# Hybrid gated recurrence and retention layer with Strassen-Winograd projections and gated output

A Trainium2 kernel in Tile, and a series of changes to it. Each change is traced through the code, then its result is given.

The kernel normalises and modulates 2048 tokens in two superblocks of 1024, and forms each projection quad after the first from seven Strassen-Winograd block products of float32r high and low parts. TensorE work goes through `InOrder`, which keeps matmuls and transposes in program order, and the products accumulate in the PSUM tags `x0`, `x1` and `v`. The results feed a gated recurrence and a retention that run as background generators: `burst` steps each one and steps again those that yielded "mid". VectorE, ScalarE and GpSimd do the elementwise work, and intermediate blocks travel through DRAM tiles, mostly on the `nc.sync` queue. Tile orders accesses by recorded dependencies and by tag slots, among them 28 of `A`, 4 of `tp`, 5 of `r` and 3 of `bw`.

## The inputs

The reference program's inputs, by name, type and shape:

~~~text
x: float32 [1, 2048, 1024]
c: float32 [1, 1024]
norm_g: float32 [1, 1024]
w_ada: float32 [1, 1024, 3072]
b_ada: float32 [1, 3072]
w_in: float32 [1, 1024, 9216]
hg_lb_logits: float32 [2, 1024]
hg_norm_g: float32 [1, 1024]
ret_norm_g: float32 [1, 1024]
w_out: float32 [1, 1024, 1024]
final_g: float32 [1024]
~~~

## The kernel

This version passes the check below. Parts that the changes do not touch are left out, as marked.

~~~python
from contextlib import ExitStack, contextmanager
from itertools import chain
import concourse.bass as bass
import concourse.tile as tile
from concourse import mybir
from concourse.masks import make_identity
from concourse._compat import with_exitstack
F32 = mybir.dt.float32
F32R = mybir.dt.float32r
I32 = mybir.dt.int32
U8 = mybir.dt.uint8
AF = mybir.ActivationFunctionType
ALU = mybir.AluOpType
AX = mybir.AxisListType
PSUM = bass.MemoryType.PSUM
DRAM = bass.MemoryType.DRAM
EPS = 1e-6
D = 1024
L = 2048
P = 128
KT = D // P
H = 8
NP = H // 2
SB = 1024
NSB = L // SB
BLK = 512
NBLK = SB // BLK
CH = SB // P
NA = 28
NBW = 3
NR = 5
NCC = 5
NTP = 4
NQP = 3
NVH = 2
GAP = 8.0
FIRST = 2
ORDER = """a0 v0 b0 v1 a1 b1 v2 a2 A0 B0 v3 a3 A1 B1 v4 b2 a4 A2 B2 v5 a5 A3 B3 v6 b3 a6 A4 B4 v7 a7 A5 B5 B6 A6 B7 A7"""
def all_quads():
    return [(sb, x[0], int(x[1])) for sb in range(NSB) for x in ORDER.split()]
QUADS = all_quads()
NQ = len(QUADS)
def product_order():
    made = [(5, 1), (3, 1), (6, 1)]
    for i in range(1, NQ):
        n = i + 1
        made += [(2, n), (7, i), (1, n), (5, n), (4, i), (3, n), (6, n)] if n < NQ else [(7, i), (4, i)]
    return made
@with_exitstack
def tile_hybrid(ctx: ExitStack, tc: tile.TileContext, a: dict, out: bass.AP):
    nc = tc.nc
    V, S, G = nc.vector, nc.scalar, nc.gpsimd
    class InOrder:
        def matmul(self, **kw):
            return tc.keep_in_program_order(nc.tensor.matmul(**kw))
        def transpose(self, **kw):
            return tc.keep_in_program_order(nc.tensor.transpose(**kw))
    PE = InOrder()
    cpool = ctx.enter_context(tc.tile_pool(name="cpool", bufs=1))
    apool = ctx.enter_context(tc.tile_pool(name="apool", bufs=1))
    wpool = ctx.enter_context(tc.tile_pool(name="wpool", bufs=1))
    upool = ctx.enter_context(tc.tile_pool(name="upool", bufs=1))
    dpool = ctx.enter_context(tc.tile_pool(name="dpool", bufs=1, space=DRAM))
    pp = ctx.enter_context(tc.tile_pool(name="pp", bufs=1, space=PSUM))
    small = {"o": 2, "lv": 1, "x0": 1, "x1": 1, "v": 1}
    def bank(name, tag):
        return pp.tile([P, 512], F32, name=name, tag=tag, bufs=small[tag])
    def tmp(name, cols=512):
        return upool.tile([P, cols], F32, name=name, tag="tp", bufs=NTP)
    def dram(name, shape):
        return dpool.tile(shape, F32, name=name, tag=name)
    def const(name, shape, src, dt=F32):
        t = cpool.tile(shape, dt, name=name, tag=name)
        nc.sync.dma_start(out=t, in_=src)
        return t
    lates = []
    def const_(name, shape, src, dt=F32):
        t = cpool.tile(shape, dt, name=name, tag=name)
        lates.append((t, src))
        return t
    NC = 4 * NBLK
    msk = cpool.tile([P, 4, NC, 16], U8, name="msk", tag="msk")
    dmsk = cpool.tile([P, NC, 2], U8, name="dmsk", tag="dmsk")
    def late_consts():
        m32 = upool.tile([P, 512], I32, name="m32", tag="tp", bufs=NTP)
        nc.sync.dma_start(out=m32[:, 0:66], in_=a["msk"])
        G.tensor_copy(
            out=msk, in_=m32[:, 0:64].rearrange("p (l t) -> p l t", l=4).unsqueeze(2).broadcast_to([P, 4, NC, 16])
        )
        G.tensor_copy(out=dmsk, in_=m32[:, 64:66].unsqueeze(1).broadcast_to([P, NC, 2]))
        for t, src in lates:
            nc.sync.dma_start(out=t, in_=src)
        V.tensor_scalar(out=epsx, in0=epsx, scalar1=float(P), scalar2=None, op0=ALU.mult)
        V.tensor_scalar(out=gnt, in0=gnt, scalar1=float(P) ** 0.5, scalar2=None, op0=ALU.mult)
    ident = cpool.tile([P, P], F32, name="ident", tag="ident")
    make_identity(nc, ident)
    mhalf = cpool.tile([P, 1], F32, name="mhalf", tag="mhalf")
    V.memset(mhalf, -0.5)
    ones = cpool.tile([P, P], F32, name="ones", tag="ones")
# ... lines 100 to 103 left out
    for t in range(8):
# ... lines 105 to 107 left out
        xrows.append(pool.tile([P, n], F32, name=f"xrow{t}", tag=tag, bufs=bufs)[:, 0:1024])
    def load_rows(t):
        nc.sync.dma_start(out=xrows[t], in_=a["x"][t * P : (t + 1) * P, :])
# ... lines 111 to 115 left out
    lb = cpool.tile([P, H], F32, name="lb", tag="lb")
    omlb = cpool.tile([P, H], F32, name="omlb", tag="omlb")
    nomlb = cpool.tile([P, H], F32, name="nomlb", tag="nomlb")
    sc = cpool.tile([P, KT], F32, name="sc", tag="sc")
# ... lines 120 to 122 left out
    def lower_bounds():
        lbt = tmp("lbt", 4 * H)
        V.tensor_tensor(out=lbt[:, 0:H], in0=lg[:, 0:H], in1=lg[:, H : 2 * H], op=ALU.max)
        V.tensor_tensor(out=lbt[:, H : 2 * H], in0=lg[:, 0:H], in1=lbt[:, 0:H], op=ALU.subtract)
        V.tensor_tensor(out=lbt[:, 2 * H : 3 * H], in0=lg[:, H : 2 * H], in1=lbt[:, 0:H], op=ALU.subtract)
        S.activation(out=lbt[:, H : 3 * H], in_=lbt[:, H : 3 * H], func=AF.Exp)
        V.tensor_tensor(out=lbt[:, 3 * H : 4 * H], in0=lbt[:, H : 2 * H], in1=lbt[:, 2 * H : 3 * H], op=ALU.add)
        V.reciprocal(lbt[:, 3 * H : 4 * H], lbt[:, 3 * H : 4 * H])
        V.tensor_tensor(out=lb, in0=lbt[:, H : 2 * H], in1=lbt[:, 3 * H : 4 * H], op=ALU.mult)
        V.tensor_scalar(out=omlb, in0=lb, scalar1=-1.0, scalar2=1.0, op0=ALU.mult, op1=ALU.add)
        V.tensor_scalar(out=nomlb, in0=lb, scalar1=1.0, scalar2=-1.0, op0=ALU.mult, op1=ALU.add)
    def rstd_of(dst, ss, n, eps=None):
        w = ss.shape[-1]
        if eps is None:
            G.tensor_scalar(out=ss, in0=ss, scalar1=n * EPS, scalar2=None, op0=ALU.add)
        else:
            G.tensor_tensor(out=ss, in0=ss, in1=eps, op=ALU.add)
        G.tensor_tensor(out=dst, in0=ss, in1=mhalf.broadcast_to([P, w]), op=ALU.pow)
    epsx = const_("epsx", [P, H], a["epsx"])
    gC = const_("gC", [P, NP], a["gC"])
    zeta = const_("zeta", [P, H], a["zeta"])
    gnt = const_("gnt", [P, 2 * H], a["gn"].rearrange("s n (j e) -> e (s n j)", j=2))
    ad = cpool.tile([P, NC, 32], F32, name="ad", tag="ad")
    G.memset(ad, 0.0)
    junk = cpool.tile([P, P], mybir.dt.bfloat16, name="junk", tag="junk")
    mT_dram = [dram(f"mT{sb}_{b}", [H, P, BLK]) for sb in range(NSB) for b in range(NBLK)]
    class Background:
        def __init__(self):
            self.lanes = []
            self.side = []
            self.late = []
            self.since = 0.0
            self.beat = 0.0
            self.now = 0.0
            self.posts = []
        def burst(self):
            done = False
            now = list(self.lanes)
            while now:
                again = []
                for g in now:
                    try:
                        said = next(g)
                    except StopIteration:
                        self.lanes.remove(g)
                        done = True
                        continue
                    done = done or said is not True
                    if said == "mid":
                        again.append(g)
                now = again
            return done
        def post(self, wait, fn):
            self.posts.append((self.now + wait, fn))
        def deliver(self, all_=False):
            some = False
            for x in list(self.posts):
                if all_ or x[0] <= self.now:
                    self.posts.remove(x)
                    x[1]()
                    some = True
            return some
        def aside(self):
            done = False
            for g in list(self.side):
                try:
                    done = (next(g) is not True) or done
                except StopIteration:
                    self.side.remove(g)
                    done = True
            return done
        def tick(self, w):
# ... lines 195 to 204 left out
        def force(self):
            self.since = 0.0
            self.now += 1.0
            self.deliver()
            return self.burst() | self.aside()
        def drain(self):
            for _ in range(4000):
                if not (self.lanes or self.side or self.posts):
                    return
                self.force()
            raise RuntimeError("the background does not end")
    bg = Background()
    held = {}
    def take(tag, cap):
        n = 0
        while held.get(tag, 0) >= cap:
            bg.force()
            n += 1
            if n > 400:
                raise RuntimeError(f"no {tag} is freed")
        if n:
            print("forced", tag, n)
        held[tag] = held.get(tag, 0) + 1
    def give(tag, n=1):
        held[tag] -= n
    combos = {}
    CNAMES = ("A11", "A12", "A22", "S1", "S3", "S2", "S4")
    def halves(t):
        return t[:, 0, :], t[:, 1, :]
    def a_tile(name):
        return halves(apool.tile([P, 2, 512], F32R, name=name, tag="A", bufs=NA))
    def split_into(t, src):
        S.activation(out=t[0], in_=src, func=AF.Copy)
        return V.tensor_tensor(out=t[1], in0=src, in1=t[0], op=ALU.subtract)
    def combine(h11, h12, h21, h22, use):
        for nm, t in (("A11", h11), ("A12", h12), ("A22", h22)):
            use(nm, t)
        V.tensor_tensor(out=h22, in0=h21, in1=h22, op=ALU.subtract)
        use("S1", h22)
        V.tensor_tensor(out=h21, in0=h11, in1=h21, op=ALU.subtract)
        use("S3", h21)
        V.tensor_tensor(out=h11, in0=h22, in1=h11, op=ALU.subtract)
        use("S2", h11)
        V.tensor_tensor(out=h12, in0=h12, in1=h11, op=ALU.add)
        use("S4", h12)
    def resident(sb, j):
        def use(nm, src):
            t = combos[sb, nm, j] = a_tile(f"{nm}_{sb}_{j}")
            split_into(t, src)
        return use
    def sums_of(sb, j):
        use = resident(sb, j)
        return lambda nm, src: use(nm, src) if nm[0] == "S" else None
    modp, amul = {}, {}
    mods = cpool.tile([P, 2 * KT], F32, name="mods", tag="mods")
    def ada_load(kt):
        made = []
        for i in range(2):
            w = apool.tile([P, 1024], F32, name=f"wa{kt}_{i}", tag="A", bufs=NA)
            nc.sync.dma_start(out=w, in_=a["w_ada"][kt, i])
            made.append(w)
        return made
    def row_of_c():
        scb = apool.tile([P, 1024], F32, name="scb", tag="A", bufs=NA)
        dgs = apool.tile([P, 1024], F32, name="dgs", tag="A", bufs=NA)
        for i in range(2):
            dg = dgs[:, i * 512 : (i + 1) * 512]
            for k4 in range(4):
# ... lines 273 to 275 left out
                )
            ps = bank(f"scp{i}", "v")
            PE.matmul(out=ps, lhsT=ones, rhs=dg, start=True, stop=True)
            V.tensor_copy(out=scb[:, i * 512 : (i + 1) * 512], in_=ps)
        return scb
# ... lines 281 to 292 left out
    def wsrc(q, b):
        kind, n = QUADS[q][1:]
        k, side = 2 * (b // 2), b % 2
        src, col = {
            "a": (lambda: a["w_a"][n // 2], 2 * (n % 2) + side),
            "v": (lambda: a["w_c"][n // 2], n % 2 + 2 * side),
            "b": (lambda: a["w_b"][n], side),
            "A": (lambda: a["w_d"][n], 2 * side),
            "B": (lambda: a["w_d"][n], 1 + 2 * side),
        }[kind]
        return src()[k : k + 2, :, :, col * P : (col + 1) * P].rearrange("k p i c -> p i k c")
    def as_src(t):
        return t.rearrange("p (i k c) -> p i k c", k=2, i=2)
    seq = [(1, 1), (2, 1)] + product_order()
    class Weights:
        def __init__(self):
            self.raw = {}
            self.parts = {}
            self.nload = 0
            self.nsplit = 0
            self.free = NR
            self.order = [(1, 11), (1, 12)]
            for m, q in seq:
                want = {2: (2,), 1: (0,), 5: (1,), 3: (3,)}.get(m, ())
                if q < FIRST:
                    want = {5: (0, 1), 3: (3,), 6: (2,)}.get(m, ())
                self.order += [(q, b) for b in want]
        def tile(self, nm):
            self.free -= 1
            return wpool.tile([P, 512], F32, name=nm, tag="r", bufs=NR)
        def load(self, reserve=0):
            while self.nload < len(self.order) and self.free > reserve:
                q, b = self.order[self.nload]
                t = self.raw[q, b] = self.tile(f"w{q}_{b}")
                nc.scalar.dma_start(out=as_src(t), in_=wsrc(q, {11: 0, 12: 2}.get(b, b)))
                self.nload += 1
        def have(self, q, b):
            while (q, b) not in self.raw:
                if not self.free:
                    raise RuntimeError(f"no weight tile for {QUADS[q]} {b}")
                self.load(0)
            return self.raw[q, b]
        def drop(self, q, b):
            del self.raw[q, b]
            self.free += 1
        def add(self, out, x, y):
            V.tensor_tensor(out=out, in0=x, in1=y, op=ALU.add)
        def split(self, t):
            m, q = seq[self.nsplit]
            have = self.have
            with tc.high_priority(offset=PRIO):
                first = q < FIRST
                if m == 5:
                    self.add(have(q, 0), have(q, 0), have(q, 1))
                elif m == 6:
                    self.add(have(q, 0), have(q, 0), have(q, 3))
                b = {1: 11 if first else 0, 2: 12 if first else 2, 3: 3, 4: 2, 5: 0, 6: 0, 7: 1}[m]
                src = have(q, b)
                if QUADS[q][1] == "b":
                    x = src.rearrange("p (k h two d) -> p two k h d", k=4, h=2, two=2)
                    y = [z.rearrange("p (k two h d) -> p two k h d", k=4, h=2, two=2) for z in t]
# ... lines 354 to 360 left out
            if m == 6:
                self.drop(q, 0)
                self.drop(q, 3)
            if m in (7, 4) or first and m < 3:
                self.drop(q, b)
            self.parts[m, q] = t
            self.nsplit += 1
            self.load()
        def pump(self, upto):
            while self.nsplit < min(upto, len(seq)):
                m, q = seq[self.nsplit]
                self.split(halves(wpool.tile([P, 2, 512], F32R, name=f"b{m}_{q}", tag="bw", bufs=NBW)))
    PRIO = 400
    W = Weights()
    ACOMBO = {1: "A11", 2: "A12", 3: "S4", 4: "A22", 5: "S1", 6: "S2", 7: "S3"}
# ... lines 376 to 388 left out
    PEV = 600
    def stash(nm, ps):
        t = upool.tile([P, 512], F32, name=nm, tag="cc", bufs=NCC)
        S.activation(out=t, in_=ps, func=AF.Copy)
        return t
# ... lines 394 to 419 left out
    def xtag(q):
        return f"x{q % 2}"
    def product(i):
        m, q = seq[i]
        if m == 2:
            ps = yb[q] = bank(f"y{q}", xtag(q))
        elif m == 1:
            ps = xb[q] = bank(f"x{q}", xtag(q))
        elif m == 5:
            ps = vb[q] = bank(f"v{q}", "v")
        elif m == 3:
            ps = vb[q]
        else:
            ps = xb[q]
        W.pump(i + NBW)
        for j in range(4):
            product_step(ps, m, q, j, m in (1, 2, 5) and j == 0, j == 3)
            bg.tick(1.0)
        W.parts.pop((m, q))
        after(m, q)
# ... lines 440 to 462 left out
    def take_a(sb, h, ch, tb, z):
        if (ch, tb) == (0, 0):
# ... lines 465 to 467 left out
            f = upool.tile([P, NBLK, 513], F32, name=f"f{h}_{sb}", tag="f", bufs=1)
            k = upool.tile([P, NBLK * 512 + 1], F32, name=f"k{h}_{sb}", tag="k", bufs=2)
            q = upool.tile([P, NBLK * 512], F32, name=f"q{h}_{sb}", tag="q", bufs=2)
            V.memset(f[:, :, 512:513], 1.0)
            fkq[h, sb] = (f, k, q)
        f, k, q = fkq[h, sb]
        sg = tmp(f"sg{h}_{sb}_{ch}_{tb}")
        S.activation(out=sg, in_=z, func=AF.Sigmoid)
        if ch == 0:
# ... lines 477 to 488 left out
    def take_v(sb, h, s, tb, z):
        y = tmp(f"vt{s}_{h}_{sb}_{tb}")
        V.transpose(out=y, in_=z)
        dst = (vdr[h // 2, sb][h % 2] if s else vd[h, sb])[tb * BLK : (tb + 1) * BLK, :]
        def store():
            for i in range(4):
                nc.sync.dma_start(
                    out=dst[:, 32 * i : 32 * i + 32].rearrange("(b a) j -> a b j", a=32),
                    in_=y[32 * i : 32 * i + 32, :].rearrange("a (b j) -> a b j", j=32),
                )
            vsent[s, h, sb * NBLK + tb] = bg.now
        bg.post(5.0, store)
        if (s, tb) == (0, 1) and h % 2:
            bg.lanes.insert(0, retention(h // 2, sb))
    lin = dram("lin", [3, 32, L])
    def tables():
        for i, nm in enumerate(("cos", "sin")):
            x, y = tmp(f"tab{i}"), tmp(f"tabt{i}")
            nc.sync.dma_start(out=x, in_=a[nm])
            V.transpose(out=y, in_=x)
            for two in range(i + 1):
# ... lines 510 to 512 left out
                for j in range(4):
                    nc.sync.dma_start(
                        out=lin[i + two].rearrange("d (c j a) -> j d c a", j=4, a=32)[j],
                        in_=y[32 * j : 32 * j + 32, :].rearrange("d (c a) -> d c a", a=32),
                    )
    rots = {}
    def load_rot(q, tb):
        b = QUADS[q][0] * NBLK + tb
        ct, sn = tmp(f"ct{q}_{tb}"), tmp(f"sn{q}_{tb}")
        sl = slice(b * BLK, (b + 1) * BLK)
        G.dma_start(out=ct, in_=lin[0, :, sl].unsqueeze(0).broadcast_to([4, 32, BLK]))
        for two in range(2):
            G.dma_start(
                out=sn[64 * two : 64 * two + 64, :], in_=lin[1 + two, :, sl].unsqueeze(0).broadcast_to([2, 32, BLK])
            )
        rots[tb] = ct, sn
    def take_b(sb, p, s, tb, z):
        b = sb * NBLK + tb
        nm = f"{s}_{p}_{b}"
        ct, sn = rots[tb]
        sw = tmp(f"sw{nm}")
        r = tmp(f"ro{nm}") if (s, tb) == (0, 1) else z
        V.tensor_tensor(out=sw[64:128, :], in0=z[0:64, :], in1=sn[0:64, :], op=ALU.mult)
        V.tensor_tensor(out=sw[0:64, :], in0=z[64:128, :], in1=sn[64:128, :], op=ALU.mult)
        V.tensor_tensor(out=r, in0=z, in1=ct, op=ALU.mult)
        V.tensor_tensor(out=r, in0=r, in1=sw, op=ALU.add)
        def store():
            dst = rd[p, sb][s].rearrange("(h two d) t -> two h d t", two=2, d=32)[:, :, :, tb * BLK : (tb + 1) * BLK]
            for two in range(2):
                nc.sync.dma_start(out=dst[two], in_=r[64 * two : 64 * two + 64, :])
            rsent[s, p, b] = bg.now
        bg.post(6.0, store)
    gpart, mus, uts, half, waits = {}, {}, {}, {}, {}
    def fetch_u(q, tb):
        sb, kind, h = QUADS[q]
        s, b = "AB".index(kind), sb * NBLK + tb
        n = 0
        while usent.get((s, h, b), bg.now) > bg.now - 5.0:
            bg.force()
            n += 1
            if n > 400:
                raise RuntimeError(f"no u {s} {h} {b}")
        if n:
            print("forced u", s, h, b, n)
        ut = mus[h, s, tb] = upool.tile([P, 512], F32, name=f"mu{s}_{h}_{b}", tag="mu", bufs=4)
        nc.sync.dma_start(out=ut, in_=ud[s, h, b])
    def turned_u(h, s, tb, tag):
        ps = uts[h, s, tb] = bank(f"uT{h}_{s}_{tb}", tag)
        for c in range(4):
            PE.transpose(
                out=ps[:, c * P : (c + 1) * P], in_=mus[h, s, tb][:, c * P : (c + 1) * P], identity=ident
            )
    def take_g(sb, h, s, ch, tb, z):
        b = sb * NBLK + tb
        nm = f"{s}_{h}_{b}"
        if ch == 0:
            sg = tmp(f"sz{nm}")
            S.activation(out=sg, in_=z, func=AF.Sigmoid)
            if tb == 0:
# ... lines 572 to 586 left out
        else:
            waits[0] = (xtag(seq_q[0]), h, s, tb, lambda: meet(sb, h, s, tb, g))
    def meet(sb, h, s, tb, g):
        b = sb * NBLK + tb
# ... lines 591 to 599 left out
            def store():
                nc.sync.dma_start(out=mT_dram[b][h], in_=m)
                msent[h, b] = bg.now
            bg.post(8.0, store)
    msent = {}
    def tree(h, sb, f, k, q):
        nm = f"{h}_{sb}"
        NU = NBLK
        f0 = upool.tile([P, NU], F32, name=f"f0{nm}", tag="f0", bufs=2)
# ... lines 609 to 612 left out
        qk0 = upool.tile([P, 32 * NU], F32, name=f"qk0{nm}", tag="qk0", bufs=1)
# ... lines 614 to 691 left out
        tl = upool.tile([P, NC], F32, name=f"tl{nm}", tag="tl", bufs=2)
# ... lines 693 to 703 left out
    def normed(pos, dsts, nm, eps=None):
        n = len(pos)
        ss = upool.tile([P, 2], F32, name=f"ss{nm}", tag="ss", bufs=4)
        rr = upool.tile([P, 2], F32, name=f"rr{nm}", tag="rr", bufs=4)
        for i in range(n):
            S.activation(out=junk, in_=pos[i], func=AF.Square, accum_out=ss[:, i : i + 1])
        rstd_of(rr[:, 0:n], ss[:, 0:n], P, eps)
        for i in range(n):
            S.activation(out=dsts[i], in_=pos[i], func=AF.Copy, scale=rr[:, i : i + 1])
    def send_u(s, h, b, c, u):
        def store():
            nc.sync.dma_start(out=ud[s, h, b][:, (c - 1) * P : (c + 1) * P], in_=u.rearrange("p c e -> p (c e)"))
            if c == 3:
                usent[s, h, b] = bg.now
        bg.post(5.0, store)
    def hgrn_out(h, sb):
        st = upool.tile([P, P], F32, name=f"st{h}_{sb}", tag="st", bufs=2)
# ... lines 721 to 723 left out
        def fetch(n):
            b = sb * NBLK + n // 4
            t = upool.tile([P, 2, P], F32, name=f"vh{h}_{sb}_{n}", tag="vh", bufs=NVH)
            nc.sync.dma_start(out=t, in_=vd[h, sb][n * P : (n + 2) * P, :].rearrange("(c t) e -> t c e", t=P))
            for c in range(2):
                vs[n + c] = t[:, c, :]
                age[n + c] = bg.now
        nf = 0
        def ahead(n):
            nonlocal nf
            while nf < CH and nf <= n + 2:
                t = vsent.get((0, h, sb * NBLK + nf // 4))
                if t is None or t > bg.now - 6.0:
                    return
                fetch(nf)
                nf += 2
        for bb in range(NBLK):
# ... lines 741 to 750 left out
            for cc in range(4):
                if cc % 2 == 0:
                    u = upool.tile([P, 2, P], F32, name=f"uh{h}_{b}_{cc}", tag="uh", bufs=2)
# ... lines 754 to 779 left out
                if cc == 3:
                    if bb == NBLK - 1:
# ... lines 782 to 787 left out
                        else:
                            pass
                yield
    hnext = [0]
    rnext = [(0, 0)]
    def retention(p, sb):
        h0 = 2 * p
        g0 = sb * CH
        while rnext[0] != (sb, p):
            yield True
        rs = upool.tile([P, P], F32, name=f"rs{p}_{sb}", tag="rs", bufs=1)
        if sb:
            nc.sync.dma_start(out=rs, in_=rstd_d[p])
        qks, kzs, vrs, scms, age, u = {}, {}, {}, {}, {}, {}
        rows = [slice(64 * j, 64 * j + 64) for j in range(2)]
        dT = upool.tile([P, 256], F32, name=f"dT{p}_{sb}", tag="dT", bufs=1)
        nc.sync.dma_start(out=dT, in_=a["dT"][:, h0 * P : (h0 + 2) * P])
        def fetch(n):
            g = g0 + n
            qks[n] = upool.tile([P, 2, P], F32, name=f"rqk{p}_{g}", tag="rqk", bufs=NQP)
            sl = slice(n * P, (n + 1) * P)
            nc.sync.dma_start(out=qks[n], in_=rd[p, sb][:, :, sl].rearrange("s p t -> p s t"))
            age[n] = bg.now
        def fetch_v(n):
            g = g0 + n
            vrs[n] = upool.tile([P, 2, P], F32, name=f"vr{p}_{g}", tag="vr", bufs=2)
            sl = slice(n * P, (n + 1) * P)
            nc.sync.dma_start(out=vrs[n], in_=vdr[p, sb][:, sl, :].rearrange("j t e -> t j e"))
        n = nf = 0
        while n <= CH:
            while nf < CH and nf <= n + 1:
                b = sb * NBLK + nf // 4
                ts = [rsent.get((s, p, b)) for s in range(2)] + [vsent.get((1, h0 + j, b)) for j in range(2)]
                if any(t is None or t > bg.now - 5.0 for t in ts):
                    break
                fetch(nf)
                nf += 1
            if n < CH and (n not in age or bg.now < age[n] + 6.0):
                yield True
                continue
            if n < CH:
                fetch_v(n)
            m, g = n - 1, g0 + n - 1
            last = g == L // P - 1
            pt = pp.tile([P, 2, 512], F32, name=f"rt{p}_{g0 + n}", tag="rt", bufs=1)
            x = pt[:, 0, P : 2 * P]
            po = bank(f"por{p}_{g0 + n}", "o")
            if n < CH:
                kz = po[:, P : 2 * P]
                PE.transpose(out=kz, in_=qks[n][:, 1, :], identity=ident)
                for j, r in enumerate(rows):
                    PE.matmul(out=pt[:, j, 0:P], lhsT=qks[n][r, 1, :], rhs=qks[n][r, 0, :], start=True, stop=True)
            if n:
                vb_ = [vrs[m][:, j, :] for j in range(2)]
                pos = [po[:, 0:P], pt[:, 1, P : 2 * P]]
                if g:
                    for j, r in enumerate(rows):
                        PE.matmul(
                            out=pos[j], lhsT=qks[m][r, 0, :], rhs=rs[r, :], start=True, stop=False, skip_group_check=True
                        )
                if not last:
                    for j, r in enumerate(rows):
                        PE.matmul(out=x[r, :], lhsT=kzs[m][:, r], rhs=vb_[j], start=True, stop=True)
                for j in range(2):
                    PE.matmul(
                        out=pos[j], lhsT=scms[m][:, j], rhs=vb_[j], start=g == 0, stop=True, skip_group_check=True
                    )
            if n < CH:
                scms[n] = upool.tile([P, 2, P], F32, name=f"scm{p}_{g0 + n}", tag="scm", bufs=2)
                V.tensor_tensor(out=scms[n], in0=pt[:, :, 0:P], in1=dT.rearrange("p (j t) -> p j t", j=2), op=ALU.mult)
                kzs[n] = upool.tile([P, P], F32, name=f"rkz{p}_{g0 + n}", tag="rkz", bufs=2)
                for j, r in enumerate(rows):
                    S.activation(out=kzs[n][:, r], in_=kz[:, r], func=AF.Copy, scale=zeta[:, h0 + j : h0 + j + 1])
            if n:
                if g and not last:
                    V.scalar_tensor_tensor(
                        out=rs, in0=rs, scalar=gC[:, p : p + 1], in1=x, op0=ALU.mult, op1=ALU.add
                    )
                elif g == 0:
                    V.tensor_copy(out=rs, in_=x)
                b = g // 4
                if m % 2 == 0:
                    for j in range(2):
                        u[j] = upool.tile([P, 2, P], F32, name=f"ur{h0 + j}_{g}", tag="ur", bufs=4)
                normed(pos, [u[j][:, m % 2, :] for j in range(2)], f"r{p}_{g}", epsx[:, h0 : h0 + 2])
                if m % 2:
                    for j in range(2):
# ... lines 875 to 879 left out
            n += 1
            yield
    hsd, htd = {}, {}
    def next_h(sb):
        for tb in range(NBLK):
            b = sb * NBLK + tb
            rb = upool.tile([P, 512], F32, name=f"rb{b}", tag="mu", bufs=4)
            for t in range(4):
                ss = upool.tile([P, 2], F32, name=f"xss{b}_{t}", tag="ss", bufs=4)
                xt = []
                for i in range(2):
                    xt.append(tmp(f"xt{b}_{t}_{i}"))
                    nc.sync.dma_start(out=xt[i], in_=a["x"][(4 * b + t) * P : (4 * b + t + 1) * P, i * 512 : (i + 1) * 512])
                yield
                yield
                for i in range(2):
                    S.activation(out=xt[i], in_=xt[i], func=AF.Square, accum_out=ss[:, i : i + 1])
                r = upool.tile([P, 2], F32, name=f"xr{b}_{t}", tag="rr", bufs=4)
                V.tensor_tensor(out=r[:, 0:1], in0=ss[:, 0:1], in1=ss[:, 1:2], op=ALU.add)
                rstd_of(r[:, 0:1], r[:, 0:1], D)
                dg = tmp(f"dgr{b}_{t}", P)
                G.tensor_scalar(out=dg, in0=ident, scalar1=r[:, 0:1], scalar2=None, op0=ALU.mult)
                yield
                yield
                ps = bank(f"rb{b}_{t}", "lv")
                PE.matmul(out=ps[:, 0:P], lhsT=ones, rhs=dg, start=True, stop=True)
                S.activation(out=rb[:, t * P : (t + 1) * P], in_=ps[:, 0:P], func=AF.Copy)
            for kt in range(KT):
                x = tmp(f"xT{b}_{kt}")
                nc.sync.dma_start(out=x, in_=a["x_t"][kt, :, b * BLK : (b + 1) * BLK])
                yield
                yield
                V.tensor_tensor(out=x, in0=x, in1=rb, op=ALU.mult)
                S.activation(out=x, in_=x, func=AF.Identity, scale=amul[kt], bias=modp[kt])
                htd[tb, kt] = dram(f"hT{b}_{kt}", [P, 512])
                nc.sync.dma_start(out=htd[tb, kt], in_=x)
        for j in range(4):
            hs = []
            for tb, kt in ((0, j), (0, 4 + j), (1, j), (1, 4 + j)):
                hs.append(tmp(f"hT{tb}_{kt}"))
                nc.sync.dma_start(out=hs[-1], in_=htd[tb, kt])
            yield
            yield
            def keep(nm, src):
                t = hsd[sb, nm, j] = dram(f"hs{sb}_{nm}_{j}", [P, 512])
                nc.sync.dma_start(out=t, in_=src)
            combine(*hs, keep)
            yield
            yield
    def change_h(sb):
        for nm in ("A12", "S1", "A11", "S4", "S2", "S3", "A22"):
            for j in range(4):
                x = tmp(f"hl{sb}_{nm}_{j}")
                nc.sync.dma_start(out=x, in_=hsd[sb, nm, j])
                t = combos[sb, nm, j] = a_tile(f"{nm}_{sb}_{j}")
                split_into(t, x)
                yield
    def opening():
        was = {0: ada_load(0)}
# ... lines 939 to 942 left out
        sqj = upool.tile([P, 1024], mybir.dt.bfloat16, name="sqj", tag="tp", bufs=NTP)
        raws = {}
        def stats(t):
            ss = upool.tile([P, 2], F32, name=f"x0ss{t}", tag="ss", bufs=4)
            S.activation(out=sqj, in_=xrows[t], func=AF.Square, accum_out=ss[:, 0:1])
            r = upool.tile([P, 2], F32, name=f"x0r{t}", tag="rr", bufs=4)
            rstd_of(r[:, 0:1], ss[:, 0:1], D)
            S.activation(out=xrows[t], in_=xrows[t], func=AF.Copy, scale=r[:, 0:1])
        def turned(tb, kt):
            ps = bank(f"xps{tb}_{kt}", ("lv", "v")[tb])
            for n in range(4):
                PE.transpose(
                    out=ps[:, n * P : (n + 1) * P], in_=xrows[4 * tb + n][:, kt * P : (kt + 1) * P], identity=ident
                )
            if tb:
                x = tmp(f"h0_{tb}_{kt}")
            elif kt == 3:
                x = upool.tile([P, 512], F32, name="h0_3", tag="cc", bufs=NCC)
            elif kt == 7:
                x = tmp("h0_7")
            else:
                if kt < 4:
                    raws[kt] = apool.tile([P, 2, 512], F32, name=f"h0_{kt}", tag="A", bufs=NA)
                x = raws[kt % 4][:, kt // 4, :]
            S.activation(out=x, in_=ps, func=AF.Identity, scale=amul[kt], bias=modp[kt])
            return x
        def split_a(tb, kt, x):
            if kt < 4 and tb:
                t = [upool.tile([P, 512], F32R, name=f"A21_{kt}_{i}", tag="mu", bufs=4) for i in range(2)]
                split_into(t, x)
                return t
            nm = "A22" if tb else ("A11", "A12")[kt // 4]
            t = combos[0, nm, kt % 4] = a_tile(f"{nm}_0_{kt % 4}")
            split_into(t, x)
            return t
        hs, ats = {}, {}
        KO = [0, 4, 1, 5, 2, 6, 3, 7]
        def prepare(tb, s):
            kt = KO[s]
            if tb == 0:
                ada(kt, was.pop(kt), scb)
            hs[tb, kt] = turned(tb, kt)
            ats[tb, kt] = split_a(tb, kt, hs[tb, kt])
        def plain_step(ps, b, at, kt):
            j = kt % 4
            at_j = j % 2 * 2 + j // 2
            ls = [z[:, at_j * P : (at_j + 1) * P] for z in plain[b]]
            for n, (x, y) in enumerate(((0, 0), (0, 1), (1, 0))):
                PE.matmul(
                    out=ps, lhsT=ls[x], rhs=at[y], start=kt == KO[0] and n == 0, stop=kt == KO[-1] and n == 2,
                    skip_group_check=True,
                )
        def part_tile(nm, tag, bufs):
            return [upool.tile([P, 512], F32R, name=f"{nm}_{x}", tag=tag, bufs=bufs) for x in range(2)]
# ... lines 997 to 999 left out
        def plain_split(b):
            w = W.tile(f"wp{b}")
            nc.scalar.dma_start(out=as_src(w), in_=wsrc(0, b))
            if b < 3:
                t = halves(wpool.tile([P, 2, 512], F32R, name=f"bp{b}", tag="bw", bufs=NBW))
            else:
                t = part_tile("bp3", "cc", NCC)
            split_into(t, w)
            W.free += 1
            plain[b] = t
# ... lines 1010 to 1016 left out
        W.split(halves(upool.tile([P, 2, 512], F32R, name="b2_1", tag="af", bufs=1)))
        two = pp.tile([P, 2, 512], F32, name="c01_y1", tag="rt", bufs=1)
# ... lines 1019 to 1053 left out
    af = upool.tile([P, NC, P], F32, name="af", tag="af", bufs=1)
    G.memset(af, 0.0)
    gate, wod, mts, xts, sss, pro = {}, {}, {}, {}, {}, {}
    def ada_row(j):
        acc = upool.tile([P, 512], F32, name=f"acc{j}", tag="mu", bufs=4)
        for kt in range(KT):
            w = tmp(f"wg{j}_{kt}")
            nc.sync.dma_start(out=w, in_=a["w_gate"][j, kt])
            yield
            yield
            if kt == 0:
                V.tensor_scalar(out=acc, in0=w, scalar1=sc[:, 0:1], scalar2=None, op0=ALU.mult)
            else:
                V.scalar_tensor_tensor(out=acc, in0=w, scalar=sc[:, kt : kt + 1], in1=acc, op0=ALU.mult, op1=ALU.add)
        bgt = tmp(f"bg{j}")
        nc.sync.dma_start(out=bgt, in_=a["bgate"][:, j * 512 : (j + 1) * 512].broadcast_to([P, 512]))
        for _ in range(2):
            yield
        ps = bank(f"gps{j}", "lv")
        PE.matmul(out=ps, lhsT=ones, rhs=acc, start=True, stop=True)
        V.tensor_tensor(out=acc, in0=ps, in1=bgt, op=ALU.add)
        nc.sync.dma_start(out=gated[j], in_=acc)
    def load_wo():
        take("f", 1)
        both = upool.tile([P, 1024], F32, name="gates", tag="f", bufs=1)
        for nh in range(2):
            gate[nh] = both[:, nh * 512 : (nh + 1) * 512]
            nc.sync.dma_start(out=gate[nh], in_=gated[nh])
            for kt in range(KT):
                w = tmp(f"wr{kt}_{nh}")
                nc.sync.dma_start(out=w, in_=a["w_o"][kt // 2, nh][:, kt % 2, :])
                t = wod[kt, nh] = a_tile(f"wo{kt}_{nh}")
                V.tensor_tensor(out=w, in0=w, in1=gate[nh], op=ALU.mult)
                split_into(t, w)
                yield
    def out_m(t):
        mts[t] = []
        for q4 in range(2):
            mr = tmp(f"mr{t}_{q4}")
            nc.sync.dma_start(
                out=mr.rearrange("p (k t) -> p k t", t=P),
                in_=mT_dram[t // 4][4 * q4 : 4 * q4 + 4, :, (t % 4) * P : (t % 4 + 1) * P].rearrange("k p t -> p k t"),
            )
            m = a_tile(f"m{t}_{q4}")
            split_into(m, mr)
            mts[t].append(m)
    def out_half(t, nh):
        if nh == 0:
            xts[t] = apool.tile([P, 1024], F32, name=f"xo{t}", tag="A", bufs=NA)
            nc.sync.dma_start(out=xts[t], in_=a["x"][t * P : (t + 1) * P, :])
            sss[t] = upool.tile([P, 2], F32, name=f"oss{t}", tag="ss", bufs=4)
        xh = [xts[t][:, i * 512 : (i + 1) * 512] for i in range(2)]
        ss = sss[t]
        fg = pro["fg"]
        ps = bank(f"ops{t}_{nh}", ("x0", "x1", "v")[pro["n"] % 3])
        pro["n"] += 1
        for kt in range(KT):
            hi, lo = mts[t][kt // 4]
            sl = slice((kt % 4) * P, (kt % 4 + 1) * P)
            wh, wl = wod[kt, nh]
            for n, (x, y) in enumerate(((hi, wh), (hi, wl), (lo, wh))):
                PE.matmul(out=ps, lhsT=x[:, sl], rhs=y, start=kt == 0 and n == 0, stop=kt == KT - 1 and n == 2)
            bg.tick(1.0)
        yt = tmp(f"y{t}_{nh}")
        V.tensor_tensor(out=xh[nh], in0=xh[nh], in1=ps, op=ALU.add)
        if t < L // P - 1 or nh == 0:
            S.activation(out=yt, in_=xh[nh], func=AF.Square, accum_out=ss[:, nh : nh + 1])
        else:
            V.tensor_tensor_reduce(
                out=yt, in0=xh[nh], in1=xh[nh], scale=1.0, scalar=0.0, op0=ALU.mult, op1=ALU.add, accum_out=ss[:, 1:2]
            )
        if nh == 0:
            V.tensor_tensor(out=xh[0], in0=xh[0], in1=fg[:, 0:512], op=ALU.mult)
            return
        r = upool.tile([P, 2], F32, name=f"or{t}", tag="rr", bufs=4)
# ... lines 1129 to 1137 left out
    def meet_last():
        tag, h, s, tb, fn = waits.pop(0)
        turned_u(h, s, tb, tag)
        fn()
    def some(gen, n):
        for _ in range(n):
            next(gen, None)
    NEXT = {(1, 0): 4, (3, 0): 4, (6, 0): 4, (2, 1): 4, (7, 0): 4, (4, 0): 4, (1, 1): 4}
    mid = max(i for i, q in enumerate(QUADS) if q[0] == 0)
    for i in range(2, len(seq)):
        m, q = seq[i]
        kind = QUADS[q][1]
        if m == 6 and 0 in waits:
            meet_last()
        if kind in "AB" and m == 6:
            turned_u(QUADS[q][2], "AB".index(kind), 0, "v")
        if kind in "AB" and m in (2, 1):
            fetch_u(q, 2 - m)
        if kind == "b" and m == 2:
            load_rot(q, 0)
        if m == 2 and QUADS[q - 1][1] == "b":
            load_rot(q - 1, 1)
        if QUADS[q] == (0, "a", 5) and m == 1:
            bg.side.append(next_h(1))
        if QUADS[q] == (1, "a", 5) and m == 1:
            bg.side.append(chain(ada_row(0), ada_row(1)))
        if (m, q) == (1, mid):
            pro["h"] = change_h(1)
        if (m, q - mid) in NEXT:
            some(pro["h"], NEXT[m, q - mid])
        if q == NQ - 1:
            if m == 1:
# ... lines 1170 to 1172 left out
            if m == 4:
                pro["fg"] = apool.tile([P, 1024], F32, name="fg", tag="A", bufs=NA)
                nc.sync.dma_start(out=pro["fg"], in_=a["fg"].broadcast_to([P, 1024]))
                V.tensor_scalar(
                    out=pro["fg"], in0=pro["fg"], scalar1=float(D) ** 0.5, scalar2=None, op0=ALU.mult
                )
                out_m(0)
        product(i)
    meet_last()
    pro["n"] = 0
    T0 = 2
    order = [(t, nh) for nh in range(2) for t in range(T0)] + [(t, nh) for t in range(T0, L // P) for nh in range(2)]
    nm = 1
    for t, nh in order:
        while nm < min(t + 3, L // P):
            if nm == CH:
                bg.drain()
            out_m(nm)
            nm += 1
        out_half(t, nh)
    bg.drain()
def _constants():
# ... lines 1195 to 1224 left out
    def cols(o, n):
        return np.arange(o, o + n)
    w = np.asarray(w_in)[0]
    def tiles(idx, n):
        return w[:, idx].reshape(KT // 2, 2, P, n).transpose(0, 2, 1, 3)
# ... lines 1230 to 1237 left out
    def per_part(v):
        return np.asarray(v).reshape(-1, P).T
# ... lines 1240 to 1260 left out
def kernel(**inputs):
# ... lines 1262 to 1268 left out
    for name, arr in arrays.items():
        feeds[f"in_{name}_dram"] = arr
        args[name] = nc.dram_tensor(f"in_{name}_dram", arr.shape, _mybir.dt.from_np(arr.dtype), kind="ExternalInput").ap()
    out = nc.dram_tensor("out_0_dram", (L, D), _mybir.dt.float32, kind="ExternalOutput").ap()
# ... lines 1273 to 1277 left out
~~~

## The check

Each version is built for the chip and then run in the instruction-level simulator with its race detector on. The run must end, and the outputs must be finite and agree with the reference within bounds. A version can fail by a data race (a PSUM bank conflict among them), a semaphore race, a deadlock, NaN or inf, wrong values, a read of memory that it has not written, or a refusal by the build. The simulator fills memory that was never written with NaN and refuses most reads of bytes that still belong to an earlier tile. Tile gives a tile its slot at its first write; tiles of one tag take their slots in the order in which the code first writes them, while other ready work may be reordered; a deadlock over slots is found when the kernel is built.

## Change 1, to the kernel above

~~~diff
--- before.py
+++ after.py
@@ -520,9 +520,9 @@
         b = QUADS[q][0] * NBLK + tb
         ct, sn = tmp(f"ct{q}_{tb}"), tmp(f"sn{q}_{tb}")
         sl = slice(b * BLK, (b + 1) * BLK)
-        G.dma_start(out=ct, in_=lin[0, :, sl].unsqueeze(0).broadcast_to([4, 32, BLK]))
+        nc.sync.dma_start(out=ct, in_=lin[0, :, sl].unsqueeze(0).broadcast_to([4, 32, BLK]))
         for two in range(2):
-            G.dma_start(
+            nc.sync.dma_start(
                 out=sn[64 * two : 64 * two + 64, :], in_=lin[1 + two, :, sl].unsqueeze(0).broadcast_to([2, 32, BLK])
             )
         rots[tb] = ct, sn
~~~

The change issues the three loads of `load_rot`, which fill `ct` and `sn` from `lin`, on the `nc.sync` queue instead of the `G` queue. Two things are to be checked: whether each load still waits for the stores by which `tables` fills `lin`, and whether no load waiting on `nc.sync` for a `tp` slot stands ahead of a transfer which that slot's release needs.

`lin` is the DRAM tile `dram("lin", [3, 32, L])`. `tables` writes it with `nc.sync.dma_start`, and `load_rot` reads `lin[0, :, sl]` and `lin[1 + two, :, sl]`. Tile derives each load's wait from the accesses of that tile, whichever queue issues it. The DMA page of the Trainium skill says that a shared queue does not order a read behind an earlier write and that the full completion count does, and that count is waited for. Source and destination are float32, so nothing needs the cast or accumulate that the page ties to GpSimd.

`tp` has `NTP = 4` slots, handed out in code order of first writes, which the queue does not enter: the same tiles ask in the same order. A pair `ct`, `sn` with `sw` and `ro` makes 4. Slots that leave through `nc.sync` hold `y` of `tables` or `take_v`, the `ro` tile of `take_b`, or in `next_h` the `xT` tiles and the `hT` tiles that `keep` stores. Each such store reads a filled tile and asks for no `tp` slot. A load without a slot is not ready, so these ready stores can be placed ahead of it and the slot returns.

Verdict: it passes the check.

Result: the version passed the check.

## Change 2, on top of change 1

~~~diff
--- before.py
+++ after.py
@@ -831,14 +831,14 @@
             last = g == L // P - 1
             pt = pp.tile([P, 2, 512], F32, name=f"rt{p}_{g0 + n}", tag="rt", bufs=1)
             x = pt[:, 0, P : 2 * P]
-            po = bank(f"por{p}_{g0 + n}", "o")
             if n < CH:
-                kz = po[:, P : 2 * P]
+                kz = pt[:, 1, 2 * P : 3 * P]
                 PE.transpose(out=kz, in_=qks[n][:, 1, :], identity=ident)
                 for j, r in enumerate(rows):
                     PE.matmul(out=pt[:, j, 0:P], lhsT=qks[n][r, 1, :], rhs=qks[n][r, 0, :], start=True, stop=True)
             if n:
                 vb_ = [vrs[m][:, j, :] for j in range(2)]
+                po = bank(f"por{p}_{g}", "o")
                 pos = [po[:, 0:P], pt[:, 1, P : 2 * P]]
                 if g:
                     for j, r in enumerate(rows):
@@ -865,6 +865,11 @@
                     )
                 elif g == 0:
                     V.tensor_copy(out=rs, in_=x)
+                yield "mid"
+                for j in range(2):
+                    PE.matmul(
+                        out=pos[j], lhsT=scms[m][:, j], rhs=vb_[j], start=g == 0, stop=True, skip_group_check=True
+                    )
                 b = g // 4
                 if m % 2 == 0:
                     for j in range(2):
~~~

The change moves `kz` into `pt`, takes `po` only when `n` is nonzero, and adds a `yield "mid"` followed by a `scms[m]` matmul into `pos[j]`. Two things are to be checked: whether each `pos[j]` receives the product of `scms[m]` and `vb_[j]` exactly once per chunk, and whether `kz` shares its bank of `pt` without disturbing the sum in `pos[1]`.

The lines before the pause still issue, for both `j`, a matmul of `scms[m][:, j]` and `vb_[j]` into `pos[j]` with `start=g == 0`; the diff removes none of them. After `yield "mid"` the same matmul is issued again. `scm` has 2 slots, so `scms[m]` is intact beside `scms[n]`.

At `g == 0` both carry `start=True`, which the PSUM page of the Trainium skill describes as clearing the written bits and overwriting, so one product remains. For `g` from 1 to 15 both carry `start=False` behind the `rs` matmul with `start=True`. `pos[j]` then holds the state term once and the `scms` term twice. `normed` divides that sum by the root of its sum of squares plus `epsx`, which cannot undo a factor on one term only.

`kz` takes columns 256 to 383 of the second bank of `pt`. Its transpose and the score matmuls precede the first write of `pos[1]`, `x` lies in the first bank, and `start=True` clears bits only, so that place holds. The retention results from token 128 on are wrong.

Verdict: it gives wrong values.

Result: the version gave wrong values.

~~~text
output 0 (1, 2048, 1024): relative error 1.636e-01 (under 2e-2 is asked for); farthest at (0, 396, 908): 4.266753673553467 for 1.8090152740478516
~~~

## Change 3, on top of change 1

~~~diff
--- before.py
+++ after.py
@@ -831,14 +831,14 @@
             last = g == L // P - 1
             pt = pp.tile([P, 2, 512], F32, name=f"rt{p}_{g0 + n}", tag="rt", bufs=1)
             x = pt[:, 0, P : 2 * P]
-            po = bank(f"por{p}_{g0 + n}", "o")
             if n < CH:
-                kz = po[:, P : 2 * P]
+                kz = pt[:, 1, 2 * P : 3 * P]
                 PE.transpose(out=kz, in_=qks[n][:, 1, :], identity=ident)
                 for j, r in enumerate(rows):
                     PE.matmul(out=pt[:, j, 0:P], lhsT=qks[n][r, 1, :], rhs=qks[n][r, 0, :], start=True, stop=True)
             if n:
                 vb_ = [vrs[m][:, j, :] for j in range(2)]
+                po = bank(f"por{p}_{g}", "o")
                 pos = [po[:, 0:P], pt[:, 1, P : 2 * P]]
                 if g:
                     for j, r in enumerate(rows):
@@ -848,10 +848,6 @@
                 if not last:
                     for j, r in enumerate(rows):
                         PE.matmul(out=x[r, :], lhsT=kzs[m][:, r], rhs=vb_[j], start=True, stop=True)
-                for j in range(2):
-                    PE.matmul(
-                        out=pos[j], lhsT=scms[m][:, j], rhs=vb_[j], start=g == 0, stop=True, skip_group_check=True
-                    )
             if n < CH:
                 scms[n] = upool.tile([P, 2, P], F32, name=f"scm{p}_{g0 + n}", tag="scm", bufs=2)
                 V.tensor_tensor(out=scms[n], in0=pt[:, :, 0:P], in1=dT.rearrange("p (j t) -> p j t", j=2), op=ALU.mult)
@@ -865,6 +861,11 @@
                     )
                 elif g == 0:
                     V.tensor_copy(out=rs, in_=x)
+                yield "mid"
+                for j in range(2):
+                    PE.matmul(
+                        out=pos[j], lhsT=scms[m][:, j], rhs=vb_[j], start=g == 0, stop=True, skip_group_check=True
+                    )
                 b = g // 4
                 if m % 2 == 0:
                     for j in range(2):
@@ -956,10 +957,6 @@
                 )
             if tb:
                 x = tmp(f"h0_{tb}_{kt}")
-            elif kt == 3:
-                x = upool.tile([P, 512], F32, name="h0_3", tag="cc", bufs=NCC)
-            elif kt == 7:
-                x = tmp("h0_7")
             else:
                 if kt < 4:
                     raws[kt] = apool.tile([P, 2, 512], F32, name=f"h0_{kt}", tag="A", bufs=NA)
@@ -1074,10 +1071,8 @@
         V.tensor_tensor(out=acc, in0=ps, in1=bgt, op=ALU.add)
         nc.sync.dma_start(out=gated[j], in_=acc)
     def load_wo():
-        take("f", 1)
-        both = upool.tile([P, 1024], F32, name="gates", tag="f", bufs=1)
         for nh in range(2):
-            gate[nh] = both[:, nh * 512 : (nh + 1) * 512]
+            gate[nh] = upool.tile([P, 512], F32, name=f"gate{nh}", tag="mu", bufs=4)
             nc.sync.dma_start(out=gate[nh], in_=gated[nh])
             for kt in range(KT):
                 w = tmp(f"wr{kt}_{nh}")
@@ -1153,10 +1148,8 @@
             turned_u(QUADS[q][2], "AB".index(kind), 0, "v")
         if kind in "AB" and m in (2, 1):
             fetch_u(q, 2 - m)
-        if kind == "b" and m == 2:
-            load_rot(q, 0)
-        if m == 2 and QUADS[q - 1][1] == "b":
-            load_rot(q - 1, 1)
+        if kind == "b" and m in (2, 6):
+            load_rot(q, m // 6)
         if QUADS[q] == (0, "a", 5) and m == 1:
             bg.side.append(next_h(1))
         if QUADS[q] == (1, "a", 5) and m == 1:
~~~

The change puts the `scms[m]` matmuls after a `yield "mid"`, moves `kz`, `h0_3`, `h0_7` and the gates to other tags, and loads `rots[1]` before product 6. Two things are to be checked: whether the `NA` slots of `A` hold every `raws` tile until the last `combos` split reading it, and whether `take_b` gets a `tp` slot for `sw` beside the loaded `rots`.

With the two `elif` branches gone, `kt` 3 takes `raws[3]` from tag `A`, and `kt` 7 writes `raws[3][:, 1, :]`. Superblock 0 keeps 7 names times 4 `j` = 28 tiles in `combos`, and `NA = 28`; later quads read them all, so none is freed here. `combine` ends with `use("S4", h12)`, and `use` takes a new `A` tile before `split_into` reads `h12`.

`KO` puts 3 and 7 last. Once 27 combos are written and the other three `raws` are freed, `raws[3]` holds the 28th slot. S4 of `j` 3 needs it for its first write. `raws[3]` is released only after that same `split_into` has read its `h12`. Neither can go first.

`take_b` holds a second fault: loads before products 2 and 6 fill all 4 `tp` slots with two `ct`, `sn` pairs, while `sw` for `s` 1, `tb` 0 needs one. That is first met behind (6, 2). Product (3, 1) reads S4 and comes earlier in TensorE's program order, so the `A` circle stops the kernel first.

Verdict: it deadlocks.

Result: the version deadlocked.

~~~text
DeadlockException: Deadlock detected!
Tile dT1_0_3695 (needed by I-3696, InstDMACopy from kernel.py::804) is waiting for a slot of tag 'dT' of pool 'upool' (bufs=1); all of that tag's slots are held by dT0_0_1649.
Tile f1_0_1537 (needed by I-1540, InstMemset from kernel.py::471) is waiting for a slot of tag 'f' of pool 'upool' (bufs=1); all of that tag's slots are held by f0_0_760.
Tile w2_3_878 (needed by I-879, InstDMACopy from kernel.py::327) is waiting for a slot of tag 'r' of pool 'wpool' (bufs=5); all of that tag's slots are held by w1_1_325, w1_2_333, w2_0_828, w2_1_830, w2_2_338.
Tile b7_1_875 (needed by I-876, InstActivation from kernel.py::237) is waiting for a slot of tag 'bw' of pool 'wpool' (bufs=3); all of that tag's slots are held by b2_2_846, b3_1_819, b6_1_822.
[cut]
~~~

## Change 4, on top of change 1

~~~diff
--- before.py
+++ after.py
@@ -831,14 +831,14 @@
             last = g == L // P - 1
             pt = pp.tile([P, 2, 512], F32, name=f"rt{p}_{g0 + n}", tag="rt", bufs=1)
             x = pt[:, 0, P : 2 * P]
-            po = bank(f"por{p}_{g0 + n}", "o")
             if n < CH:
-                kz = po[:, P : 2 * P]
+                kz = pt[:, 1, 2 * P : 3 * P]
                 PE.transpose(out=kz, in_=qks[n][:, 1, :], identity=ident)
                 for j, r in enumerate(rows):
                     PE.matmul(out=pt[:, j, 0:P], lhsT=qks[n][r, 1, :], rhs=qks[n][r, 0, :], start=True, stop=True)
             if n:
                 vb_ = [vrs[m][:, j, :] for j in range(2)]
+                po = bank(f"por{p}_{g}", "o")
                 pos = [po[:, 0:P], pt[:, 1, P : 2 * P]]
                 if g:
                     for j, r in enumerate(rows):
@@ -848,10 +848,6 @@
                 if not last:
                     for j, r in enumerate(rows):
                         PE.matmul(out=x[r, :], lhsT=kzs[m][:, r], rhs=vb_[j], start=True, stop=True)
-                for j in range(2):
-                    PE.matmul(
-                        out=pos[j], lhsT=scms[m][:, j], rhs=vb_[j], start=g == 0, stop=True, skip_group_check=True
-                    )
             if n < CH:
                 scms[n] = upool.tile([P, 2, P], F32, name=f"scm{p}_{g0 + n}", tag="scm", bufs=2)
                 V.tensor_tensor(out=scms[n], in0=pt[:, :, 0:P], in1=dT.rearrange("p (j t) -> p j t", j=2), op=ALU.mult)
@@ -865,6 +861,11 @@
                     )
                 elif g == 0:
                     V.tensor_copy(out=rs, in_=x)
+                yield "mid"
+                for j in range(2):
+                    PE.matmul(
+                        out=pos[j], lhsT=scms[m][:, j], rhs=vb_[j], start=g == 0, stop=True, skip_group_check=True
+                    )
                 b = g // 4
                 if m % 2 == 0:
                     for j in range(2):
@@ -1147,16 +1148,14 @@
     for i in range(2, len(seq)):
         m, q = seq[i]
         kind = QUADS[q][1]
-        if m == 6 and 0 in waits:
+        if m == 3 and 0 in waits:
             meet_last()
         if kind in "AB" and m == 6:
             turned_u(QUADS[q][2], "AB".index(kind), 0, "v")
         if kind in "AB" and m in (2, 1):
             fetch_u(q, 2 - m)
-        if kind == "b" and m == 2:
-            load_rot(q, 0)
-        if m == 2 and QUADS[q - 1][1] == "b":
-            load_rot(q - 1, 1)
+        if kind == "b" and m in (1, 6) and q >= FIRST:
+            load_rot(q, m // 6)
         if QUADS[q] == (0, "a", 5) and m == 1:
             bg.side.append(next_h(1))
         if QUADS[q] == (1, "a", 5) and m == 1:
@@ -1178,6 +1177,8 @@
                 )
                 out_m(0)
         product(i)
+        if (m, q) == (6, 2):
+            load_rot(2, 1)
     meet_last()
     pro["n"] = 0
     T0 = 2
~~~

The change moves `kz` into `pt`, puts the `scms[m]` matmuls after a `yield "mid"`, runs `meet_last` before product 3, and reschedules `load_rot`. Two things are to be checked: whether `take_b` can get a `tp` slot for `sw` while the `ct` and `sn` tiles already loaded are held, and whether `meet_last` at `m == 3` finds its `mus` tile loaded and its x bank released.

Quads 2 and 5 are b0 and b1. `load_rot(q, 0)` now precedes product 1 and `load_rot(q, 1)` precedes product 6, which makes two `ct`, `sn` pairs and fills `NTP = 4`. The second block of `tb` 0 sums products 1 and 6 with 5 and 3, so its `take_b` follows product 6 and first writes a `sw`.

In quad 2 the extra `load_rot(2, 1)` replaces `rots[1]`. The pair loaded before product 6 therefore has no reader, and its slots return when the loads land. Quad 5 has no extra load. Its `sw` waits, while `sn` of `tb` 0 is read by the multiplies that write `sw`. `ct` of `tb` 0 is read by the multiply into `r`, which is `z` there and must follow their reads of `z`. The `tb` 1 pair waits for a `take_b` whose own `sw` is first written later. All 4 slots stay held.

`waits` is filled in `take_g`, for "A" and "B" quads, the first at index 8. `meet_last` at `m == 3` is not reached before the circle closes at quad 5.

Verdict: it deadlocks.

Result: the version deadlocked.

~~~text
DeadlockException: Deadlock detected!
Tile dT1_0_3701 (needed by I-3702, InstDMACopy from kernel.py::804) is waiting for a slot of tag 'dT' of pool 'upool' (bufs=1); all of that tag's slots are held by dT0_0_1655.
Tile f2_0_2634 (needed by I-2637, InstMemset from kernel.py::471) is waiting for a slot of tag 'f' of pool 'upool' (bufs=1); all of that tag's slots are held by f1_0_1543.
Tile sw1_1_0_1956 (needed by I-1957, InstTensorTensor from kernel.py::535) is waiting for a slot of tag 'tp' of pool 'upool' (bufs=4); all of that tag's slots are held by ct5_0_1744, ct5_1_1931, sn5_0_1745, sn5_1_1932.
Tile vh1_0_4_2887 (needed by I-2888, InstDMACopy from kernel.py::727) is waiting for a slot of tag 'vh' of pool 'upool' (bufs=2); all of that tag's slots are held by vh1_0_0_2310, vh1_0_2_2312.
[cut]
~~~
